# A change to a kernel

A Trainium2 kernel in raw Bass. Each change is traced through the code before it is run; then its result is given, and at the end why.

## The inputs

From the reference program:

~~~python
D_MODEL = 1024
BATCH = 1
SEQ = 512
DEPTH = 2
CHUNK = 64
N_MIXERS = 2
N_A = (DEPTH + 1) // 2
N_B = DEPTH // 2
D_RNN = D_MODEL
RG_BLOCKS = 4
RG_BW = D_RNN // RG_BLOCKS
CONV_W = 4
RG_C = 8.0
SB_HEADS = 16
SB_HEAD_DIM = D_MODEL // SB_HEADS
Q_BLOCK = 128
D_FF = int(math.ceil(8 * D_MODEL / 3 / 256) * 256)
RMS_EPS = 1e-6
GRID_W = 64
HEAD_DIM = 64
BLOCK = 128
A_HEADS = 8
A_KV = 2
B_HEADS = 8
B_KV = 2
WINDOW = 128
C_HEADS = 16
NA_ROWS = 8
NA_COLS = 16
MEM_LEN = 256
M_HEADS = 4
M_HEAD_DIM = 128
MEM_W = M_HEADS * M_HEAD_DIM
REL_BUCKETS = 32
REL_MAX_DIST = 128
ROPE_THETA = 10000.0
EPS = 1e-6
MIX_EVEN = A_HEADS * HEAD_DIM + B_HEADS * HEAD_DIM + MEM_W
MIX_ODD = C_HEADS * HEAD_DIM + MEM_W
SPLIT_EVEN = [A_HEADS * HEAD_DIM, A_KV * HEAD_DIM, A_KV * HEAD_DIM,
              B_HEADS * HEAD_DIM, B_KV * HEAD_DIM, B_KV * HEAD_DIM,
              MEM_W, MIX_EVEN]
IN_EVEN = sum(SPLIT_EVEN)
IN_ODD = sum(SPLIT_ODD)
N_EVEN = (DEPTH + 1) // 2
def setup_inputs(seed=0):
    out = dict(first_inputs(seed))
    for name, value in second_inputs(seed + 1).items():
        if name != "x":
            out[name + "_2"] = value
    return out
def setup_inputs(seed=0):
    import zlib
    import numpy as np
    out = dict(_drawn_inputs(seed))
    spreads = {}
    factors = {'norm_mix_g': 3.058,
     'norm_ffn_g': 2.798,
     'a_b_r': 8.0,
     'a_b_i': 8.0,
     'final_g': 2.829,
     'norm_gain_2': 5.211,
     'mem_norm_gain_2': 8.0,
     'q_norm_a_2': 8.0,
     'k_norm_a_2': 8.0,
     'sink_b_2': 8.0,
     'rel_bias_2': 3.503}
    for name, (base, spread) in spreads.items():
        noise = np.random.default_rng([zlib.crc32(name.encode()), seed]).standard_normal(out[name].shape)
        drawn = base * np.exp(spread * noise) if base else spread * noise
        out[name] = __import__('jax').numpy.asarray(drawn.astype(out[name].dtype))
    for name, factor in factors.items():
        out[name] = (out[name] * factor).astype(out[name].dtype)
    return out
~~~

## The kernel

This version passes the check below. Parts that the changes do not touch are left out, as marked.

~~~python
import math
from contextlib import ExitStack
import numpy as np
import concourse.bass as bass
from concourse import mybir
ACT = mybir.ActivationFunctionType
ALU = mybir.AluOpType
AX = mybir.AxisListType
F32 = mybir.dt.float32
F32R = mybir.dt.float32r
P = 128
S = 512
D = 1024
KD = D // P
# ... lines 15 to 49 left out
def wait(eng, sem, value):
    if not isinstance(value, int) or value > 0:
        eng.wait_ge(sem, value)
STICK, GQA, WIN, MEMA, NBR = "stick", "gqa", "win", "mem", "nbr"
# ... lines 54 to 66 left out
NORMS = {n: i for i, n in enumerate(("mem", "mix0", "ffn0", "mix1", "ffn1", "final", "even", "odd", "final2"))}
SQUARES = {n: 8 * (i if i < NORMS["even"] else i - 1) for n, i in NORMS.items()}
# ... lines 69 to 94 left out
def program(nc, a):
    with ExitStack() as ctx:
        def sb(name, shape, dt=F32):
            return ctx.enter_context(nc.sbuf_tensor(name, shape, dt))
        def sem(name):
            return ctx.enter_context(nc.semaphore(name))
        def dram(name, shape):
            return nc.dram_tensor(name, shape, F32, kind="Internal").ap()
        X = sb("X", [P, KD, S])
# ... lines 104 to 112 left out
        ones = sb("ones", [P, P])
        sq = sb("sq", [P, 2, S])
        acc = sb("acc", [P, S])
        rstd = sb("rstd", [P, S])
        warm = sb("warm", [P, 1])
        root_col = sb("root_col", [P, 2, 8])
        gs = sb("gs", [P, 2 * S + 4])
        rt = sb("rt", [P, S])
# ... lines 121 to 143 left out
        PT = part(6144, 2, 4 * S)
# ... lines 145 to 147 left out
        beta = [scr[:, 10240:11264], sq.rearrange("p a b -> p (a b)")]
# ... lines 149 to 152 left out
        Em = [[Em0[:, 0, :], Em0[:, 1, :]], [sq.rearrange("p a b -> p (a b)")[:, 0:8 * 112],
# ... lines 154 to 157 left out
        yt, xr, rf = acc, gx, rm
        ring = [QT[:, 0, :], QT[:, 1, :], sq[:, 0, :], sq[:, 1, :]]
# ... lines 160 to 162 left out
        ps = [ctx.enter_context(nc.psum_tensor(f"ps{i}", [P, S], F32)) for i in range(2)]
        sc, tr = (ctx.enter_context(nc.psum_tensor(n, [P, 2, S], F32)) for n in ("sc", "tr"))
# ... lines 165 to 168 left out
        w_in = [sem("w_in0"), sem("w_in1")]
        w_hi, w_lo = sem("w_hi"), sem("w_lo")
        w_used = sem("w_used")
        taken = sem("taken")
        mem_in, v_in, k_in = [sem("mem_in0"), sem("mem_in1")], sem("v_in"), sem("k_in")
        x_in = [sem(f"x_in{m}") for m in range(KD)]
        c_in, rope_in, rel_in = sem("c_in"), sem("rope_in"), sem("rel_in")
        sq_ok, acc_ok = sem("sq_ok"), sem("acc_ok")
        ms_ok, std_ok, rc_ok, rs_ok, bc_ok = (sem(n) for n in ("ms_ok", "std_ok", "rc_ok", "rs_ok", "bc_ok"))
        sg_ok, sg2_ok, acc2_ok = sem("sg_ok"), sem("sg2_ok"), sem("acc2_ok")
        prod_ok = sem("prod_ok")
        hh_ok, h_ok, r_ok = sem("hh_ok"), sem("h_ok"), sem("r_ok")
        xr_ok, gfe_ok, th_ok = sem("xr_ok"), sem("gfe_ok"), sem("th_ok")
        s_gate, gs_ok, qs_ok = sem("s_gate"), sem("gs_ok"), sem("qs_ok")
        x_ok, xf_ok = sem("x_ok"), sem("xf_ok")
        s_silu, s_prod = sem("s_silu"), sem("s_prod")
        yh_ok, y_ok = sem("yh_ok"), sem("y_ok")
        lam_e, lam_ok, dv = sem("lam_e"), sem("lam_ok"), sem("dv")
        xe_ok, ge_ok, xc_ok, ri_mm = sem("xe_ok"), sem("ge_ok"), sem("xc_ok"), sem("ri_mm")
        ri_ok, at_ok, m2_ok, mult_ok = sem("ri_ok"), sem("at_ok"), sem("m2_ok"), sem("mult_ok")
        yr_ok, wri_in, a_ok, pad_ok = sem("yr_ok"), sem("wri_in"), sem("a_ok"), sem("pad_ok")
        t_s, t_nm, t_e, t_p, t_t, t_pt = (sem(n) for n in ("t_s", "t_nm", "t_e", "t_p", "t_t", "t_pt"))
        t_in, t_nr = sem("t_in"), sem("t_nr")
        t_av = sem("t_av")
        v_tp, v_ok = sem("v_tp"), sem("v_ok")
        sb_ok, yt_ok = sem("sb_ok"), sem("yt_ok")
        one_ok = sem("one_ok")
        qa_ms, qa_std, qa_rc, qa_rs, qa_bc, qa_qn, qa_sw, qa_t, q_ok, k_ok = (
            sem(n) for n in ("qa_ms", "qa_std", "qa_rc", "qa_rs", "qa_bc", "qa_qn", "qa_sw", "qa_t", "q_ok", "k_ok"))
        ka_own, kb_ok, rf_ok, ns_ok = sem("ka_own"), sem("kb_ok"), sem("rf_ok"), sem("ns_ok")
        rel_mm, rel_ok, rel_st = sem("rel_mm"), sem("rel_ok"), sem("rel_st")
        ew_in, en_in = [sem("ew_in0"), sem("ew_in1")], [sem("en_in0"), sem("en_in1")]
# ... lines 201 to 206 stand in the diff
        @block.sync
        def _(sp):
            def load(u, slot, src):
                wait(sp, w_lo, u - 1)
                sp.dma_start(Wr[:, slot, 0:src.shape[1]], src).then_inc(w_in[slot], 16)
            sp.dma_start(vec[:, :], a["vec"]).then_inc(v_in, 16)
            for pos, row in enumerate(HEAD):
                load(pos, pos % 2, a["w8"][row])
                if pos < 2:
                    ms = slice(4 * pos, 4 * pos + 4)
                    sp.dma_start(memX[:, ms, :], a["mem"][:, ms, :]).then_inc(mem_in[pos], 16)
                if 3 <= pos < 11:
                    sp.dma_start(X[:, pos - 3, :], a["x"][:, pos - 3, :]).then_inc(x_in[pos - 3], 16)
            row0 = {}
            for name, kc, n in STREAM:
# ... lines 222 to 225 left out
                if name == "even_in":
                    for j in range(n):
                        load(u0 + j, j % 2, w[row + EVEN_ROWS[j]])
                    continue
# ... lines 230 to 237 stand in the diff
        def _(pool):
            for dst, src in ((ident[:, :], "ident"), (ones[:, :], "ones")):
                pool.dma_start(dst, a[src]).then_inc(c_in, 16)
            pool.wait_ge(mem_in[1], 16)
# ... lines 242 to 255 left out
            for i in range(12):
                m = i - 3
                if 1 <= m < KD:
                    pool.wait_ge(sq_ok, SQUARES["mix0"] + m + 1)
                    pool.wait_ge(acc_ok, SQUARES["mix0"] + m)
                    pool.tensor_tensor(acc[:, :], acc[:, :], sq[:, m % 2, :], ALU.add).then_inc(acc_ok, 1)
# ... lines 262 to 295 left out
            def mask_bias(i, hp, par):
# ... lines 297 to 300 left out
                for lo, hi, off in ((16, 48, 0), (0, 48, 32), (0, 32, 80)):
                    w = hi - lo
                    n = w // 16
                    pool.tensor_tensor(Em[par][hp][:, 8 * off:8 * (off + w)].rearrange("p (n k c) -> p n k c", n=n, k=8),
                                       e3[:, :, lo:hi].rearrange("p k (n c) -> p n k c", n=n),
                                       nmask[:, off:off + w].rearrange("p (n c) -> p n c", n=n).unsqueeze(2)
                                       .to_broadcast([P, n, 8, 16]), ALU.add).then_inc(em_ok, 1)
# ... lines 308 to 316 left out
            for hp in range(2):
                mask_bias(0, hp, 0)
            pool.wait_ge(acc_ok, SQUARES["odd"] + KD)
            with pool.Fori(0, 3) as it:
                next_bias(2 * it + 1, 1)
# ... lines 322 to 327 stand in the diff
                hi, lo = Wh[:, slot, k * P:(k + 1) * P], Wl[:, slot, k * P:(k + 1) * P]
                pe.matmul(bank[:, 0:n], hi, rh[:, k, :], start=(k == 0), stop=False)
                pe.matmul(bank[:, 0:n], hi, rl[:, k, :], start=False, stop=False)
                return pe.matmul(bank[:, 0:n], lo, rh[:, k, :], start=False, stop=(k == kc - 1))
            def unit(u, slot, bank, kc=KD, rh=Hh, rl=Hl, n=S, ready=None, after=None):
                pe.wait_ge(w_lo, u + 1)
                for k in range(kc):
                    if ready:
                        pe.wait_ge(ready[0], ready[1] + k + 1)
                    mm = products(slot, bank, k, kc, rh, rl, n)
                    if k == kc - 1:
                        mm.then_inc(w_used, 1)
                    if after and k in after:
                        after[k]()
            def first_units(u, banks, norm):
                if norm in AFTER:
                    pe.wait_ge(x_ok, X0[AFTER[norm]] + 7)
                unit(u, 0, banks[0], ready=(h_ok, SPLITS[norm]), after={6: lambda: mean_square(norm, later=True)})
                if norm in AFTER:
                    pe.wait_ge(x_ok, X0[AFTER[norm]] + 8)
                unit(u + 1, 1, banks[1], after={3: lambda: spread(norm)})
            def mean_square(name, n=S, later=False):
                pe.wait_ge(acc_ok, SQUARES[name] + 8)
                if NORMS[name] == 0:
                    pe.wait_ge(c_in, 2 * 16)
                for c in range(n // P):
                    mm = pe.matmul(ps[6][:, c:c + 1], acc[:, c * P:(c + 1) * P], ones[:, 0:1], start=True, stop=True)
                mm.then_inc(ms_ok, 1)
                if not later:
                    spread(name, n)
            def spread(name, n=S, diag=rstd, bank=ps[6]):
                for c in range(n // P):
                    pe.wait_ge(rs_ok, ROOTS[name] + c + 1)
                    mm = pe.matmul(bank[:, c * P:(c + 1) * P], ones[:, :], diag[:, c * P:(c + 1) * P],
                                   start=True, stop=True)
                mm.then_inc(bc_ok, 1)
# ... lines 364 to 373 left out
            def begin(name, m, k0, k1):
                u, kc = UNIT0[name] + m, OUT_KC[name]
                if k0 == 0:
                    pe.wait_ge(w_lo, u + 1)
                for k in range(k0, k1):
                    pe.wait_ge(y_ok, OUT_Y[name] + k + 1)
                    mm = products(m, ps[m], k, kc, Yh, Yl, S)
                    if k == kc - 1:
                        mm.then_inc(w_used, 1)
# ... lines 383 to 397 left out
            def transpose_v(vt, n, bank=ps[7]):
                for c in range(n):
                    mm = pe.transpose(bank[:, c * P:(c + 1) * P], vt[:, c * P:(c + 1) * P], ident[:, :])
                mm.then_inc(v_tp, 1)
            def scores(kind, g, par, t, grp=0, first=False, queries=None):
# ... lines 403 to 411 left out
                for c0, c1 in zip(cuts, cuts[1:]):
                    for h in range(2):
                        lo, hi = 64 * h, 64 * h + 64
                        keys = {GQA: KT[lo:hi, grp, c0:c1], WIN: KT2[lo:hi, grp, c0:c1]}.get(kind, KT[lo:hi, par, c0:c1])
                        mm = pe.matmul(sc[:, h, c0 - k0:c1 - k0], queries[lo:hi, b * P:(b + 1) * P], keys,
                                       start=True, stop=True)
                        if c1 == k1:
                            mm.then_inc(t_s, 1)
            def turn(kind, g, t):
                pe.wait_ge(t_p, g + 2)
                wait(pe, t_pt, g)
                for h in range(2):
                    for n in range(len(key_chunks(kind, block_of(kind, t)))):
                        mm = pe.transpose(tr[:, h, n * P:(n + 1) * P], Pb[:, 2 * (t % 2) + h, n * P:(n + 1) * P], ident[:, :])
                mm.then_inc(t_t, 2)
# ... lines 427 to 430 left out
            def mem_turn(g, j):
                pe.wait_ge(t_p, g + 1)
                wait(pe, t_pt, g - 1)
                for n in range(2):
                    mm = pe.transpose(tr[:, j % 2, n * P:(n + 1) * P], Pb[:, j % 4, n * P:(n + 1) * P], ident[:, :])
                mm.then_inc(t_t, 1)
            def values(g, par, h, o):
# ... lines 438 to 440 left out
                for c in range(2):
                    mm = pe.matmul(ps[6][:, :], memVa[:, c, m * P:(m + 1) * P], PT[:, h, c * S:(c + 1) * S],
                                   start=(c == 0), stop=(c == 1), skip_group_check=True)
                mm.then_inc(t_av, 1)
            def values_pair(kind, g, par, o, grp, v_need):
# ... lines 446 to 448 left out
                for c in range(4):
                    q0, q1 = query_range(kind, c)
                    for h in range(2):
                        vb, off = {STICK: (par, h), NBR: (par, h), GQA: (0, grp), WIN: (1, grp)}[kind]
                        mm = pe.matmul(ps[6][64 * h:64 * h + 64, q0:q1],
                                       Vn[:, vb, c * P + 64 * off:c * P + 64 * off + 64], PT[:, h, c * S + q0:c * S + q1],
                                       start=(c == 0), stop=(c == 3), skip_group_check=True)
                        if c == 3:
                            mm.then_inc(t_av, 1)
            def pump(j, nu, u0, t0, slot0):
                for x in range(j * nu, (j + 1) * nu):
# ... lines 460 to 463 left out
                    mm = products((slot0 + q) % 2, ps[(slot0 + q) % 2], k, KD, Hh, Hl, S)
                    if k == 7:
                        mm.then_inc(w_used, 1)
# ... lines 467 to 484 left out
            def gates(n):
# ... lines 486 to 490 left out
                for t in range(4):
                    for k in range(2):
                        mm = pe.matmul(ps[4 + t][:, :], wri[:, t // 2, k, (t % 2) * P:(t % 2 + 1) * P], xc[:, k, :],
                                       start=(k == 0), stop=(k == 1))
                    mm.then_inc(ri_mm, 1)
            for n in range(RB):
                for q in range(4):
# ... lines 498 to 503 left out
                    if n == 0 and q == 0:
                        unit(u0, 0, ps[0], ready=(h_ok, SPLITS["mix0"]),
                             after={1: lambda: mean_square("mix0", later=True), 6: lambda: spread("mix0")})
# ... lines 507 to 524 left out
            begin("rg_out", 0, 0, 6)
            turn_mem(15)
            begin("rg_out", 1, 0, 4)
            begin("rg_out", 0, 6, 8)
            begin("rg_out", 1, 4, 8)
# ... lines 530 to 537 left out
            def pairs8(seg, kind, name, nu, nv0):
                g0, o0, ub, tb = STEP0[seg], OUT0[seg], UNIT0[name], TAKEN0[name]
                pe.wait_ge(taken, tb)
                first_units(ub, ps, "mix1" if kind == STICK else "odd")
                plain_units(name, 2, 1)
                def pair(i, par, first, last):
                    n_pump = (0 if kind == STICK else 1) if last else nu
# ... lines 545 to 547 left out
                    for t in range(4):
# ... lines 549 to 552 left out
                        pumped(2 * t)
                        if t == 0:
                            pe.wait_ge(taken, nu * i + (tb + 3))
                            wait(pe, v_ok, i + nv0)
                            transpose_v(VT[:, par, :], 4)
# ... lines 558 to 566 stand in the diff
                    pair(2 * it + 1, 1, False, False)
                    pair(2 * it + 2, 0, False, False)
# ... lines 569 to 581 stand in the diff
                pe.wait_ge(taken, TAKEN0[name] + first_q - 1)
                u = UNIT0[name] + first_q
                pe.wait_ge(w_lo, u + 1)
                for k in range(8):
                    mm = products(u % 2, ps[u % 2], k, KD, Hh, Hl, S)
                    if k == 5:
                        turn(kind, g - 2, 3)
                mm.then_inc(w_used, 1)
                values_pair(kind, g - 1, 1, o, grp, v_need)
            def mem_heads(seg, name, first_q, out):
# ... lines 592 to 617 left out
                begin(out, 0, 0, 3)
                mem_turn(g0 + 14, 6)
                begin(out, 0, 3, 6)
                mem_turn(g0 + 15, 7)
                begin(out, 0, 6, 8)
                values(g0 + 15, 1, 1, OUT0[seg] + 3)
                pe.wait_ge(taken, TAKEN0[name] + first_q + 8)
                begin(out, 0, 8, 10)
                begin(out, 1, 0, 5)
                begin(out, 0, 10, 12)
                begin(out, 1, 5, 12)
            pairs8("stick", STICK, "sb_qkv", 3, 8)
            out_proj("sb_out", KD, Y0["sb"])
            ffn(1)
            def two_mean_squares():
                mean_square("final", later=True)
                pe.wait_ge(acc2_ok, KD)
                for c in range(4):
                    mm = pe.matmul(ps[7][:, c:c + 1], sg[:, c * P:(c + 1) * P], ones[:, 0:1], start=True, stop=True)
                mm.then_inc(ms_ok, 1)
            ub, tb = UNIT0["even_in"], TAKEN0["even_in"]
            pe.wait_ge(k_in, 48)
            def head_mean(r):
                pe.wait_ge(qs_ok, r + 1)
                for c in range(4):
                    mm = pe.matmul(ps[7][:, 8 * r + 2 * c:8 * r + 2 * c + 2], Pb[:, 2 + r % 2, c * P:(c + 1) * P],
                                   blk_mean[:, 0:P:DH], start=True, stop=True)
                mm.then_inc(qa_ms, 1)
            def head_spread(r, diag=rstd, bank=ps[7]):
                pe.wait_ge(qa_rs, r + 1)
                for c in range(4):
                    mm = pe.matmul(bank[:, c * P:(c + 1) * P], diag[:, c * P:(c + 1) * P], ident[:, :],
                                   start=True, stop=True)
                mm.then_inc(qa_bc, 1)
# ... lines 652 to 657 left out
            spread("final", diag=gx, bank=ps[7])
# ... lines 659 to 665 left out
            def spread_query():
                pe.wait_ge(rf_ok, 1)
                head_spread(1, acc, ps[6])
# ... lines 669 to 671 left out
            unit(ub + 2, 0, ps[2], after={2: lambda: spread("even"), 5: first_means, 7: lambda: head_mean(1)})
# ... lines 673 to 708 left out
            g = STEP0["mem0"]
            end_pair(WIN, g, OUT0["gqa"] + 7, 1, 18, "even_in", 23)
            mem_heads("mem0", "even_in", 20, "even_out")
            out_proj("even_out", MIXC, Y0["even"])
# ... lines 713 to 719 stand in the diff
                if kc == 0:
                    return
                act.wait_ge(w_in[slot], 8 * (u - slot) + 16)
                wait(act, w_used, u - 1)
                act.activation(Wh[:, slot, 0:kc * P], Wr[:, slot, 0:kc * P], ACT.Copy).then_inc(w_hi, 1)
            def square(norm, m, src, n=S):
                wait(act, acc_ok, SQUARES[norm] + m - 1)
                act.activation(sq[:, m % 2, 0:n], src, ACT.Square).then_inc(sq_ok, 1)
            def root(norm, n=S):
                act.wait_ge(ms_ok, NORMS[norm] + 1)
                act.activation(root_col[:, 0, 0:n // P], ps[6][:, 0:n // P], ACT.Sqrt, bias=v_col("eps"),
                               scale=1.0 / D).then_inc(std_ok, 1)
            def row_scale(norm, dst=rt, bank=ps[6], n=S):
                act.wait_ge(bc_ok, NORMS[norm] + 1)
                act.activation(dst[:, 0:n], bank[:, 0:n], ACT.Copy).then_inc(r_ok, 1)
            def chunk_hi(dst, src, gain):
                act.activation(dst, src, ACT.Copy, scale=gain).then_inc(hh_ok, 1)
            def out_proj(name, norm):
                u0, x0 = UNIT0[name], X0[name]
                for m in range(KD):
                    split(u0 + m + 2, m % 2, kc_of(u0 + m + 2))
                    if norm and m == 0:
                        act.activation(warm[:, :], v_col("eps"), ACT.Sqrt)
                    if norm:
                        act.wait_ge(x_ok, x0 + m + 1)
                        if norm == "final":
                            act.wait_ge(gfe_ok, 1)
                            chunk_hi(Hh[:, m, :], X[:, m, :], gfe[:, m:m + 1])
# ... lines 748 to 753 stand in the diff
            def ffn_in(name, chunks, p0, ybase, begun=False):
                u0 = UNIT0[name]
                def body(c, par, kc0, kc1):
                    split(2 * c + u0, 0, kc0)
                    act.wait_ge(s_gate, c + p0)
                    act.activation(sq[:, par, :], sq[:, par, :], ACT.Silu).then_inc(s_silu, 1)
                    split(2 * c + (u0 + 1), 1, kc1)
                    act.wait_ge(s_prod, c + p0)
                    act.activation(Yh[:, c - 1, :], ht[:, par, :], ACT.Copy).then_inc(yh_ok, 1)
# ... lines 763 to 767 left out
            def ffn(layer, norm):
                p0, y0 = 22 * layer, Y0[f"ffn{layer}"]
                root(f"ffn{layer}")
# ... lines 771 to 775 left out
                out_proj(f"down{layer}b", norm)
            def exps(kind, g, t, i=0):
                w = P * len(key_chunks(kind, block_of(kind, t)))
                if kind == STICK:
                    act.wait_ge(t_s, g + 2)
                    wait(act, t_p, g - 2)
                    for dst, scale in ((beta, DH ** -0.5), (keep, -DH ** -0.5)):
                        ins = act.activation(dst[t % 2][:, 0:2 * w].rearrange("p (h w) -> p h w", h=2), sc[:, :, 0:w],
                                             ACT.Sigmoid, scale=scale)
                    ins.then_inc(t_e, 2)
                    return
                for h in range(2):
                    j, x = 2 * t + h, 2 * (t % 2) + h
                    if kind == GQA:
                        act.wait_ge(t_nm, NM0["gqa"] + (g - STEP0["gqa"]) + 2)
                        wait(act, t_t, g - 2)
                        act.activation(Pb[:, x, 0:w], sc[:, h, 0:w], ACT.Exp, bias=stat[:, 1, j:j + 1], scale=DH ** -0.5,
# ... lines 793 to 795 left out
                    if kind == WIN:
                        act.activation(stat[:, 4, j:j + 1], v_col("sink", 2 * i + h), ACT.Exp, bias=stat[:, 1, j:j + 1])
                    act.activation(Pb[:, x, 0:w], Pb[:, x, 0:w], ACT.Exp, bias=stat[:, 1, j:j + 1], scale=-1.0,
                                   accum_out=stat[:, 2, j:j + 1]).then_inc(t_e, 1)
            def copy_t(kind, g, t):
# ... lines 801 to 804 left out
                act.activation(PT.rearrange("p h (c q) -> p h c q", c=4)[:, :, cs[0]:cs[0] + n, b * P:(b + 1) * P],
                               tr[:, :, 0:n * P].rearrange("p h (c q) -> p h c q", c=n), ACT.Copy).then_inc(t_pt, 2)
            def mem_exps(seg, g, j):
                act.wait_ge(t_nm, NM0[seg] + (g - STEP0[seg]) + 1)
                wait(act, t_t, g - 3)
                act.activation(Pb[:, j % 4, 0:MEM], sc[:, j % 2, 0:MEM], ACT.Exp, bias=stat[:, 1, j:j + 1],
                               scale=P ** -0.5, accum_out=stat[:, 2, j:j + 1]).then_inc(t_e, 1)
            def mem_copy_t(g, j):
                b = j % 4
                act.wait_ge(t_t, g + 1)
                act.activation(PT[:, j // 4, :].rearrange("p (c q) -> p c q", c=4)[:, 0:2, b * P:(b + 1) * P],
                               tr[:, j % 2, 0:MEM].rearrange("p (c q) -> p c q", c=2), ACT.Copy).then_inc(t_pt, 1)
            def y_hi(o, chunk):
                act.wait_ge(yt_ok, o + 1)
                act.activation(Yh[:, chunk, :], yt[:, :], ACT.Copy).then_inc(yh_ok, 1)
            def copy_v(nv, par, bank=ps[7]):
# ... lines 821 to 832 stand in the diff
                square("mem", m, memX[:, m, :], MEM)
            split(3, 1, KD)
            root("mem", MEM)
            split(4, 0, KD)
            row_scale("mem", rm, n=MEM)
            def store_v(i):
                act.wait_ge(v_tp, (i - 3) if i < 8 else (i - 7))
                wait(act, m_st[i % 4], 16 * (i // 4))
                act.activation(memO[:, i % 4, :], ps[7 if i < 12 else 6 + i % 2][:, 0:MEM], ACT.Copy)                    .then_inc(v_ok, 1)
            for i in range(3, 12):
                split(i + 2, i % 2, KD)
                if i < 11:
                    act.wait_ge(x_in[i - 3], 16)
                    chunk_hi(Hh[:, i - 3, :], X[:, i - 3, :], v_col("mix0", i - 3))
                    square("mix0", i - 3, X[:, i - 3, :])
                if 5 <= i <= 8:
                    store_v(i - 1)
            root("mix0")
            row_scale("mix0")
            u0 = UNIT0["rg_in"]
            def rg_hi(n):
                for q in range(2):
                    act.wait_ge(yr_ok, 2 * n + q + 1)
                    act.activation(Yh[:, 2 * n + q, :], yr[:, q, :], ACT.Copy).then_inc(yh_ok, 1)
            def rg_decay(n, between=None):
                act.wait_ge(ri_ok, 4 * n + 4)
                act.wait_ge(lam_ok, 2)
                for q in range(2):
                    if q and between:
                        between()
                    act.activation(ga[:, q, :], gr[:, q, :], ACT.Exp, scale=lt[:, 6, 2 * n + q:2 * n + q + 1]).then_inc(a_ok, 1)
                    act.activation(gt[:, q, :], gr[:, q, :], ACT.Tanh, scale=lt[:, 7, 2 * n + q:2 * n + q + 1]).then_inc(a_ok, 1)
                act.wait_ge(a_ok, 4 * n + 4)
                act.activation(a2, ga, ACT.Square).then_inc(at_ok, 1)
            def rg_root(n):
                act.wait_ge(m2_ok, n + 1)
                act.activation(gt, gt, ACT.Sqrt).then_inc(mult_ok, 1)
            for n in range(RB):
                for q in range(2):
                    split(u0 + 4 * n + q + 2, q, KD)
                if n == 0:
                    act.wait_ge(lam_ok, 1)
                    act.activation(lt[:, 1, :], lt[:, 0, :], ACT.Exp, scale=-1.0).then_inc(lam_e, 1)
# ... lines 876 to 881 left out
                for t in range(4):
                    act.wait_ge(ri_mm, 4 * n + t + 1)
                    act.activation((gr, gi)[t // 2][:, t % 2, :], ps[4 + t][:, :], ACT.Sigmoid,
                                   bias=v_col(("b_r", "b_i")[t // 2], 2 * n + t % 2)).then_inc(ri_ok, 1)
# ... lines 886 to 911 left out
            def pairs8(seg, kind, name, nu, nv0, tags, y0):
                g0, o0, ub, tb = STEP0[seg], OUT0[seg], UNIT0[name], TAKEN0[name]
                norm = "mix1" if kind == STICK else "odd"
# ... lines 915 to 917 left out
                if kind == NBR:
                    act.activation(rf[:, :], ps[6][:, :], ACT.Copy, scale=DH ** -0.5).then_inc(rf_ok, 1)
# ... lines 920 to 983 left out
            out_proj("sb_out", "ffn1")
            ffn(1, "final")
            root("final")
            act.wait_ge(prod_ok, 2)
            act.activation(root_col[:, 0, 4:8], root_col[:, 0, 4:8], ACT.Sqrt, bias=v_col("eps"), scale=1.0 / D)\
                .then_inc(std_ok, 1)
            def head_roots(r0, r1):
                act.wait_ge(qa_ms, r1)
                act.activation(head_col[:, r0:r1, :], ps[7][:, 8 * r0:8 * r1].rearrange("p (r c) -> p r c", c=8), ACT.Sqrt,
                               bias=v_col("eps")).then_inc(qa_std, 1)
            def other_half(kt, grp):
                own, other = 64 * grp, 64 - 64 * grp
                return act.activation(kt[other:other + 64, grp, :], kt[own:own + 64, grp, :], ACT.Copy)
# ... lines 997 to 1002 left out
            act.wait_ge(bc_ok, NORMS["even"] + 1)
            act.activation(rf[:, :], ps[6][:, :], ACT.Copy).then_inc(rf_ok, 1)
# ... lines 1005 to 1049 left out
            y_hi(OUT0["mem0"] - 1, 7)
            mem_heads("mem0", "even_in", 20, 0)
            out_proj("even_out", "odd")
            pairs8("nbr", NBR, "odd_in", 4, 18, ("qn", "kn", "vn", "gate"), Y0["odd"])
            split(UNIT0["odd_in"] + 33, 1, KD)
# ... lines 1055 to 1061 stand in the diff
                if kc == 0:
                    return
                dve.wait_ge(w_hi, u + 1)
                w = slice(0, kc * P)
                dve.tensor_tensor(Wl[:, slot, w], Wr[:, slot, w], Wh[:, slot, w].bitcast(F32), ALU.subtract).then_inc(w_lo, 1)
            def add_square(norm, m, n=S):
                base = SQUARES[norm] + m
                dve.wait_ge(sq_ok, base + 1)
                if m == 0:
                    dve.tensor_copy(acc[:, 0:n], sq[:, 0, 0:n]).then_inc(acc_ok, 1)
                else:
                    dve.wait_ge(acc_ok, base)
                    dve.tensor_tensor(acc[:, 0:n], acc[:, 0:n], sq[:, m % 2, 0:n], ALU.add).then_inc(acc_ok, 1)
            def add_scaled(m):
# ... lines 1076 to 1078 left out
                else:
                    dve.wait_ge(acc2_ok, m)
                    dve.tensor_tensor(sg[:, :], sg[:, :], ht[:, m % 2, :], ALU.add).then_inc(acc2_ok, 1)
            def inverse_root(norm, n=S):
                dve.wait_ge(std_ok, NORMS[norm] + 1)
                dve.reciprocal(root_col[:, 1, 0:n // P], root_col[:, 0, 0:n // P]).then_inc(rc_ok, 1)
                dve.wait_ge(rc_ok, NORMS[norm] + 1)
                for c in range(n // P):
                    dve.tensor_scalar(rstd[:, c * P:(c + 1) * P], ident[:, :], root_col[:, 1, c:c + 1], None, ALU.mult)\
                        .then_inc(rs_ok, 1)
# ... lines 1089 to 1106 stand in the diff
                u0, x0, b0 = UNIT0[name], X0[name], OUT_BANK[name]
                for m in range(KD):
                    dve.wait_ge(w_used, u0 + m + 1)
                    if name in DOWNS:
                        wait(dve, x_ok, x0 + m)
                        dve.tensor_tensor(xr[:, :], ps[b0 + m % 2][:, :], rt[:, :], ALU.mult).then_inc(xr_ok, 1)
                        dve.wait_ge(xr_ok, DOWNS[name] + m + 1)
                        dve.tensor_tensor(X[:, m, :], X[:, m, :], xr[:, :], ALU.add).then_inc(x_ok, 1)
                    else:
                        if name == "even_out":
                            if m == 0:
                                dve.wait_ge(rf_ok, 1)
                            dve.scalar_tensor_tensor(X[:, m, :], X[:, m, :], v_col("final", m), rf[:, :],
                                                     ALU.mult, ALU.mult).then_inc(xf_ok, 1)
                            dve.wait_ge(xf_ok, m + 1)
                        dve.tensor_tensor(X[:, m, :], X[:, m, :], ps[b0 + m % 2][:, :], ALU.add).then_inc(x_ok, 1)
                    split(u0 + m + 2, m % 2, kc_of(u0 + m + 2))
                    if nrm:
                        norm_lo(nrm, m)
            def ffn_in(name, chunks, p0, y0, begun=False):
                u0 = UNIT0[name]
                def body(c, par, kc0, kc1):
                    dve.wait_ge(w_used, 2 * c + (u0 - 1))
                    dve.tensor_tensor(sq[:, par, :], ps[par][:, :], rt[:, :], ALU.mult).then_inc(s_gate, 1)
# ... lines 1131 to 1134 left out
                    dve.tensor_tensor(ht[:, par, :], sq[:, par, :], ps[2 + par][:, :], ALU.mult).then_inc(s_prod, 1)
# ... lines 1136 to 1144 left out
            def ffn(layer, nrm):
                p0, y0 = 22 * layer, Y0[f"ffn{layer}"]
                inverse_root(f"ffn{layer}")
# ... lines 1148 to 1152 left out
                out_proj(f"down{layer}b", nrm)
            def before_exp(kind, g, t, i=0, par=0):
                b = block_of(kind, t)
                w = P * len(key_chunks(kind, b))
                if kind == STICK:
# ... lines 1158 to 1160 left out
                    dve.tensor_tensor(both[:, :, w - P:w], both[:, :, w - P:w],
                                      below.unsqueeze(1).to_broadcast([P, 2, P]), ALU.mult).then_inc(t_in, 2)
# ... lines 1163 to 1174 left out
                if kind == GQA:
                    inner = IN0["gqa"] + (g - STEP0["gqa"])
                    two = slice(2 * t, 2 * t + 2)
                    dve.tensor_reduce(stat[:, 0, two], sc[:, :, 0:w], AX.X, ALU.max).then_inc(t_in, 2)
# ... lines 1179 to 1182 left out
                for h in range(2):
                    j, x = 2 * t + h, 2 * (t % 2) + h
                    if kind == WIN:
                        off = {0: P}.get(b, 0)
                        bias, least = Ew[:, 2 * (i % 2) + h, off:off + w], nsink[:, 2 * i + h:2 * i + h + 1]
                    else:
                        off = (0, 32, 32, 80)[b]
                        bias, least = Em[par][h][:, 8 * off:8 * off + w], 3e38
                    dve.tensor_tensor_reduce(Pb[:, x, 0:w], sc[:, h, 0:w], bias, -1.0, least, ALU.add, ALU.min,
                                             stat[:, 1, j:j + 1]).then_inc(sb_ok, 1)
            def after_exp(kind, g, t):
                if kind == STICK:
# ... lines 1195 to 1200 left out
                if kind == WIN:
                    dve.tensor_tensor(stat[:, 2, two], stat[:, 2, two], stat[:, 4, two], ALU.add).then_inc(t_nr, 2)
# ... lines 1203 to 1208 left out
            def mem_before_exp(seg, g, j):
                inner = IN0[seg] + (g - STEP0[seg])
                dve.wait_ge(t_s, g + 1)
                dve.tensor_reduce(stat[:, 0, j:j + 1], sc[:, j % 2, 0:MEM], AX.X, ALU.max).then_inc(t_in, 1)
# ... lines 1213 to 1221 left out
            def mixed(kind, heads_done, gate_t, y_done):
                if gate_t is not None:
                    dve.wait_ge(th_ok, y_done + (1 - Y0["even"]))
                    dve.scalar_tensor_tensor(sg[:, :], sg[:, :], 1.0, gx[:, :], ALU.add, ALU.mult).then_inc(sg_ok, 1)
# ... lines 1226 to 1236 left out
                elif kind == STICK:
                    dve.tensor_copy(yt[:, :], ps[6][:, :]).then_inc(yt_ok, 1)
                else:
                    dve.tensor_tensor(yt[:, :], ps[6][:, :], sg[:, :], ALU.mult).then_inc(yt_ok, 1)
            def y_lo(chunk, count):
# ... lines 1242 to 1251 stand in the diff
                add_square("mem", m, MEM)
            split(3, 1, KD)
            dve.wait_ge(c_in, 2 * 16)
            inverse_root("mem", MEM)
# ... lines 1256 to 1268 left out
            for i in range(3, 12):
                split(i + 2, i % 2, KD)
                take_mem(i, i % 4)
                if i < 11:
                    m = i - 3
                    chunk_lo(Hl[:, m, :], X[:, m, :], v_col("mix0", m), Hh[:, m, :], SPLITS["mix0"] + m + 1)
                if i == 3:
                    add_square("mix0", 0)
            inverse_root("mix0")
# ... lines 1278 to 1286 left out
            def decay_rates():
                dve.wait_ge(lam_e, 1)
                link(dve.tensor_scalar(lt[:, 2, :], lt[:, 1, :], 2.0, None, ALU.add))
# ... lines 1290 to 1293 left out
                for d in (13, 11, 9, 7, 5, 3):
                    link(dve.scalar_tensor_tensor(lt[:, 3, :], lt[:, 3, :], 1.0 / d, lt[:, 2, :], ALU.add, ALU.mult))
                link(dve.scalar_tensor_tensor(lt[:, 3, :], lt[:, 3, :], 1.0, lt[:, 1, :], ALU.add, ALU.mult))
                link(dve.tensor_scalar(lt[:, 4, :], lam, 0.0, 8.0, ALU.min, ALU.mult))
                link(dve.scalar_tensor_tensor(lt[:, 6, :], lt[:, 3, :], -16.0, lt[:, 4, :], ALU.mult, ALU.add))
# ... lines 1299 to 1304 left out
            def conv(n, q):
                dve.wait_ge(w_used, u0 + 4 * n + q + 1)
                dve.tensor_tensor(xp[:, q, 3:3 + S], ps[q][:, :], rt[:, :], ALU.mult).then_inc(xe_ok, 1)
# ... lines 1308 to 1310 left out
                link(dve.tensor_scalar(xc[:, q, :], xp[:, q, 3:3 + S], v_col("conv_w", 24 + c), v_col("conv_b", c),
                                       ALU.mult, ALU.add))
                for tap in (2, 1, 0):
                    ins = dve.scalar_tensor_tensor(xc[:, q, :], xp[:, q, tap:tap + S], v_col("conv_w", 8 * tap + c),
                                                   xc[:, q, :], ALU.mult, ALU.add)
# ... lines 1316 to 1323 left out
            def rg_square(n):
                dve.wait_ge(at_ok, n + 1)
                dve.scalar_tensor_tensor(gt, a2, 1.0, gt, ALU.add, ALU.mult).then_inc(m2_ok, 1)
# ... lines 1327 to 1338 left out
            def rg_gate(n, q):
                dve.wait_ge(w_used, u0 + 4 * n + q + 3)
                wait(dve, yr_ok, 2 * n)
                dve.tensor_tensor(ge[:, q, :], ps[2 + q][:, :], rt[:, :], ALU.mult).then_inc(gs_ok, 1)
# ... lines 1343 to 1370 left out
            def take(tag, u, slot, par=0, prior=0):
                dve.wait_ge(w_used, u + 1)
                bank = ps[slot][:, :]
                if tag == "gate":
                    wait(dve, sg_ok, prior)
                    dve.scalar_tensor_tensor(gx[:, :], bank, 0.5, rt[:, :], ALU.mult, ALU.mult).then_inc(taken, 1)
                elif tag in ("q", "k", "v"):
                    dst = {"q": QT, "k": KT, "v": VT}[tag][:, par, :]
                    dve.tensor_tensor(dst, bank, rt[:, :], ALU.mult).then_inc(taken, 1)
                elif tag == "mq":
                    dve.tensor_tensor(ring[par], bank, rt[:, :], ALU.mult).then_inc(taken, 1)
# ... lines 1382 to 1386 left out
                elif tag in ("kn", "vn"):
                    dve.tensor_tensor((KT if tag == "kn" else VT)[:, par, :].rearrange("p (g r c) -> p g r c", g=4, r=GR),
                                      bank.rearrange("p (r g c) -> p g r c", g=4, r=GR),
                                      rt[:, :].rearrange("p (r g c) -> p g r c", g=4, r=GR), ALU.mult).then_inc(taken, 1)
# ... lines 1391 to 1400 left out
                elif tag == "raw":
                    dve.tensor_tensor(raw[par], bank, rt[:, :], ALU.mult).then_inc(taken, 1)
            def pairs8(seg, kind, name, nu, y0, tags):
                g0, o0, ub, tb = STEP0[seg], OUT0[seg], UNIT0[name], TAKEN0[name]
                norm = "mix1" if kind == STICK else "odd"
                inverse_root(norm)
                split(ub + 2, 0, KD)
                dve.wait_ge(r_ok, SCALES[norm])
# ... lines 1409 to 1446 left out
            def mem_heads(seg, name, first_q, y0):
                g0, o0, ub = STEP0[seg], OUT0[seg], UNIT0[name]
                for q in range(4):
# ... lines 1450 to 1453 left out
                    dve.tensor_tensor((QT, KT2)[q // 2][:, q % 2, :], ps[u % 2][:, :], rt[:, :], ALU.mult).then_inc(taken, 1)
# ... lines 1455 to 1487 left out
            dve.wait_ge(std_ok, NORMS["final"] + 1)
            dve.reciprocal(root_col[:, 1, 0:4], root_col[:, 0, 0:4]).then_inc(rc_ok, 1)
            dve.wait_ge(rc_ok, NORMS["final"] + 1)
            dve.wait_ge(ms_ok, NORMS["even"] + 1)
            dve.tensor_tensor(root_col[:, 0, 4:8], ps[7][:, 0:4], root_col[:, 1, 0:4], ALU.mult).then_inc(prod_ok, 1)
            dve.wait_ge(prod_ok, 1)
            dve.tensor_tensor(root_col[:, 0, 4:8], root_col[:, 0, 4:8], root_col[:, 1, 0:4], ALU.mult).then_inc(prod_ok, 1)
            dve.wait_ge(std_ok, NORMS["even"] + 1)
            dve.reciprocal(root_col[:, 1, 4:8], root_col[:, 0, 4:8]).then_inc(rc_ok, 1)
            dve.wait_ge(rc_ok, NORMS["even"] + 1)
            dve.tensor_tensor(root_col[:, 1, 4:8], root_col[:, 1, 4:8], root_col[:, 1, 0:4], ALU.mult).then_inc(prod_ok, 1)
# ... lines 1499 to 1509 left out
            def expand(r, dst=rstd):
                dve.tensor_copy(dst[:, :].rearrange("p (n d) -> p n d", d=DH),
                                head_col[:, r, :].unsqueeze(2).to_broadcast([P, 8, DH])).then_inc(qa_rs, 1)
            def normalize(r, gain, bank=ps[7]):
# ... lines 1514 to 1516 left out
                dve.scalar_tensor_tensor(turned[r][0], raw[r], v_col(gain), bank[:, :], ALU.mult, ALU.mult).then_inc(qa_qn, 1)
# ... lines 1518 to 1523 left out
            def rotate_other(r, bank=ps[7]):
# ... lines 1525 to 1529 left out
                if r:
                    dve.tensor_tensor(raw[r], cosine, n, ALU.add).then_inc(q_ok, 1)
# ... lines 1532 to 1543 left out
            dve.tensor_tensor(relv, ps[5][0:8, :], band, ALU.add).then_inc(rel_ok, 1)
            take("v", ub + 2, 2)
            dve.wait_ge(bc_ok, NORMS["even"] + 1)
            head_inverse(0, 2, 1)
            expand(0)
            expand(1, acc)
# ... lines 1550 to 1603 left out
            out_proj("even_out", "odd")
            pairs8("nbr", NBR, "odd_in", 4, Y0["odd"], ("qn", "kn", "vn", "gate"))
            split(UNIT0["odd_in"] + 33, 1, KD)
            mixed(NBR, STEP0["mem1"] // 4, TAKEN0["odd_in"] + 32, Y0["odd"] + 7)
# ... lines 1608 to 1614 stand in the diff
    t = {"ident": np.eye(P, dtype=f), "ones": np.ones((P, P), f)}
    blk = np.where(p // DH == c // DH, f(1.0 / DH), f(0))
    swp = (p == (c ^ 16)).astype(f)
    t["consts"] = np.stack([blk, swp, (c < p).astype(f)], axis=1)
# ... lines 1619 to 1643 left out
def kernel(**inputs):
# ... lines 1645 to 1667 left out
    by_name = {"mem": np.concatenate(mem), "rg_in": w_in[rg], "rg_out": units(x["a_w_out"][0]),
               "sb_qkv": interleave(qkv[0:8], qkv[8:16], qkv[16:24]), "sb_out": units(x["b_w_out"][0]),
# ... lines 1670 to 1683 left out
    vec = {"mix0": cols(x["norm_mix_g"][0]), "mix1": cols(x["norm_mix_g"][1]), "ffn0": cols(x["norm_ffn_g"][0]),
           "ffn1": cols(x["norm_ffn_g"][1]), "final": cols(x["final_g"]), "even": cols(x["norm_gain_2"][0]),
           "odd": cols(x["norm_gain_2"][1]), "memg": cols(x["mem_norm_gain_2"]), "final2": cols(x["final_norm_gain_2"]),
# ... lines 1687 to 1704 left out
~~~

## The check

Each version is built for the chip and then run in the instruction-level simulator with its race detector on. The run must end, and the outputs must be finite and agree with the reference within bounds. A version can fail by a data race, a semaphore race, a deadlock, NaN or inf, wrong values, a read of memory that it has not written, or a refusal by the build. The simulator fills memory that was never written with NaN and refuses most reads of bytes that still belong to an earlier tile.

## Change 1, to the kernel above

~~~diff
--- before.py
+++ after.py
@@ -201,6 +201,7 @@
         em_ok = sem("em_ok")
         m_st = [sem(f"m_st{i}") for i in range(4)]
         m_in, fin = sem("m_in"), sem("fin")
+        ms2_ok, sum_ok, xg_ok, rfin_ok, xp_ok = sem("ms2_ok"), sem("sum_ok"), sem("xg_ok"), sem("rfin_ok"), sem("xp_ok")
         block = ctx.enter_context(nc.Block())
         def v_col(name, i=0):
             return vec[:, VEC[name] + i:VEC[name] + i + 1]
@@ -230,8 +231,11 @@
                 with sp.Fori(0, n // 2) as it:
                     for slot in range(2):
                         load(2 * it + (u0 + slot), slot, w[2 * it + (row + slot)])
-            for m in range(KD):
-                sp.wait_ge(xf_ok, 8 + m + 1)
+            for m in (0, 1, 6, 2, 3, 7, 4, 5):
+                if m < 6:
+                    sp.wait_ge(xf_ok, 8 + m // 2 + 1)
+                else:
+                    sp.wait_ge(xp_ok, m - 5)
                 sp.dma_start(a["out"][m], X[:, m, :]).then_inc(fin, 16)
             sp.wait_ge(fin, 16 * KD)
         @block.gpsimd
@@ -322,6 +326,10 @@
                 next_bias(2 * it + 2, 0)
             next_bias(7, 1)
             load_mem(1, "mem1", 8 + 8 + 2 + 8)
+            for m in (6, 7):
+                pool.wait_ge(xg_ok, m + 1)
+                pool.wait_ge(rfin_ok, 1)
+                pool.tensor_tensor(X[:, m, :], X[:, m, :], rt[:, :], ALU.mult).then_inc(xp_ok, 1)
         @block.tensor
         def _(pe):
             def products(slot, bank, k, kc, rh, rl, n, first_k=0):
@@ -558,9 +566,11 @@
                         if t == 1 and not first:
                             values_pair(kind, g - 3, 1 - par, i + (o0 - 1), 0, i + nv0)
                         if last and kind == STICK and t:
-                            begin("sb_out", 0, 2 * t - 2, 2 * t)
+                            begin("sb_out", *((0, 2, 4), (0, 4, 6), (1, 0, 2))[t - 1])
                         if not (first and t == 0):
                             turn(kind, g - 2, (t - 1) % 4)
+                        if last and kind == STICK and t == 0:
+                            begin("sb_out", 0, 0, 2)
                         pumped(2 * t + 1)
                 pair(0, 0, True, False)
                 with pe.Fori(0, 3) as it:
@@ -569,13 +579,14 @@
                 pair(7, 1, False, True)
                 g = g0 + 64
                 if kind == STICK:
+                    begin("sb_out", 1, 2, 3)
                     begin("sb_out", 0, 6, 7)
                     turn(kind, g - 2, 3)
-                    begin("sb_out", 1, 0, 1)
+                    begin("sb_out", 1, 3, 4)
                     values_pair(kind, g - 1, 1, o0 + 7, 0, nv0 + 8)
-                    begin("sb_out", 1, 1, 4)
+                    begin("sb_out", 1, 4, 7)
                     begin("sb_out", 0, 7, 8)
-                    begin("sb_out", 1, 4, 8)
+                    begin("sb_out", 1, 7, 8)
                 else:
                     end_pair(kind, g, o0 + 7, 0, nv0 + 8, name, 32)
             def end_pair(kind, g, o, grp, v_need, name, first_q):
@@ -713,7 +724,15 @@
             pairs8("nbr", NBR, "odd_in", 4, 18)
             mem_heads("mem1", "odd_in", 32, "odd_out")
             out_proj("odd_out", MIXC, Y0["odd"])
-            mean_square("final2")
+            pe.wait_ge(acc_ok, SQUARES["final2"] + KD - 1)
+            for c in range(4):
+                mm = pe.matmul(ps[7][:, c:c + 1], acc[:, c * P:(c + 1) * P], ones[:, 0:1], start=True, stop=True)
+            mm.then_inc(ms2_ok, 1)
+            pe.wait_ge(sq_ok, SQUARES["final2"] + KD)
+            for c in range(4):
+                mm = pe.matmul(ps[6][:, c:c + 1], sq[:, 1, c * P:(c + 1) * P], ones[:, 0:1], start=True, stop=True)
+            mm.then_inc(ms_ok, 1)
+            spread("final2")
         @block.scalar
         def _(act):
             def split(u, slot, kc):
@@ -748,6 +767,9 @@
                         elif norm != "final2":
                             chunk_hi(Hh[:, m, :], X[:, m, :], v_col(norm, m))
                         square(norm, m, X[:, m, :])
+                        if norm == "final2" and m < KD - 1:
+                            act.wait_ge(sq_ok, SQUARES[norm] + m + 1)
+                            act.activation(X[:, m, :], X[:, m, :], ACT.Copy, scale=v_col("final2", m)).then_inc(xg_ok, 1)
                         if norm == "final":
                             wait(act, acc2_ok, m - 1)
                             act.activation(ht[:, m % 2, :], X[:, m, :], ACT.Square, scale=v_col("final", m)).then_inc(sg2_ok, 1)
@@ -821,12 +843,13 @@
                 act.wait_ge(v_tp, nv)
                 act.activation(Vn[:, par, :], bank[:, :], ACT.Copy).then_inc(v_ok, 1)
             split(0, 0, KD)
-            split(1, 1, KD)
             act.wait_ge(v_in, 16)
-            act.activation(warm[:, :], v_col("eps"), ACT.Sqrt)
             for m in range(KD):
                 act.wait_ge(mem_in[m // 4], 16)
                 chunk_hi(memHh[:, m, :], memX[:, m, :], v_col("memg", m))
+                if m == 3:
+                    split(1, 1, KD)
+            act.activation(warm[:, :], v_col("eps"), ACT.Sqrt)
             for m in range(KD):
                 if m == 4:
                     split(2, 0, KD)
@@ -1055,7 +1078,11 @@
             y_hi(OUT0["mem1"] - 1, 7)
             mem_heads("mem1", "odd_in", 32, 0)
             out_proj("odd_out", "final2")
-            root("final2")
+            act.wait_ge(sum_ok, 2)
+            act.activation(root_col[:, 0, 0:4], root_col[:, 1, 0:4], ACT.Sqrt, bias=v_col("eps"), scale=1.0 / D).then_inc(std_ok, 1)
+            act.activation(X[:, KD - 1, :], X[:, KD - 1, :], ACT.Copy, scale=v_col("final2", KD - 1)).then_inc(xg_ok, 1)
+            act.wait_ge(bc_ok, NORMS["final2"] + 1)
+            act.activation(rt[:, :], ps[6][:, :], ACT.Copy).then_inc(rfin_ok, 1)
         @block.vector
         def _(dve):
             def split(u, slot, kc):
@@ -1089,18 +1116,25 @@
             def chunk_lo(dst, src, gain, hi, count):
                 dve.wait_ge(hh_ok, count)
                 dve.scalar_tensor_tensor(dst, src, gain, hi.bitcast(F32), ALU.mult, ALU.subtract).then_inc(h_ok, 1)
-            def final_norm(name, gain, xf0):
-                inverse_root(name)
-                dve.wait_ge(bc_ok, NORMS[name] + 1)
-                for m in range(KD):
-                    dve.scalar_tensor_tensor(X[:, m, :], X[:, m, :], v_col(gain, m), ps[6][:, :],
-                                             ALU.mult, ALU.mult).then_inc(xf_ok, 1)
+            def final_norm():
+                dve.wait_ge(ms2_ok, 1)
+                dve.tensor_copy(root_col[:, 0, 4:8], ps[7][:, 0:4]).then_inc(sum_ok, 1)
+                dve.wait_ge(sum_ok, 1)
+                dve.wait_ge(ms_ok, NORMS["final2"] + 1)
+                dve.tensor_tensor(root_col[:, 1, 0:4], ps[6][:, 0:4], root_col[:, 0, 4:8], ALU.add).then_inc(sum_ok, 1)
+                inverse_root("final2")
+                dve.wait_ge(rfin_ok, 1)
+                dve.wait_ge(xg_ok, KD - 2)
+                for m in range(0, 6, 2):
+                    dve.tensor_tensor(X[:, m:m + 2, :], X[:, m:m + 2, :], rt[:, :].unsqueeze(1).to_broadcast([P, 2, S]),
+                                      ALU.mult).then_inc(xf_ok, 1)
             def norm_lo(nrm, m):
                 if nrm == "final":
                     chunk_lo(Hl[:, m, :], X[:, m, :], gfe[:, m:m + 1], Hh[:, m, :], SPLITS["even"] + m + 1)
                 elif nrm != "final2":
                     chunk_lo(Hl[:, m, :], X[:, m, :], v_col(nrm, m), Hh[:, m, :], SPLITS[nrm] + m + 1)
-                add_square(nrm, m)
+                if nrm != "final2" or m < KD - 1:
+                    add_square(nrm, m)
                 if nrm == "final":
                     add_scaled(m)
             def out_proj(name, nrm):
@@ -1242,10 +1276,11 @@
                 dve.wait_ge(yh_ok, count)
                 dve.tensor_tensor(Yl[:, chunk, :], yt[:, :], Yh[:, chunk, :].bitcast(F32), ALU.subtract).then_inc(y_ok, 1)
             split(0, 0, KD)
-            split(1, 1, KD)
             dve.wait_ge(v_in, 16)
             for m in range(KD):
                 chunk_lo(memHl[:, m, :], memX[:, m, :], v_col("memg", m), memHh[:, m, :], m + 1)
+                if m == 3:
+                    split(1, 1, KD)
             for m in range(KD):
                 if m == 4:
                     split(2, 0, KD)
@@ -1608,7 +1643,7 @@
             y_lo(7, Y0["odd"] + 8)
             mem_heads("mem1", "odd_in", 32, Y0["odd"])
             out_proj("odd_out", "final2")
-            final_norm("final2", "final2", 8)
+            final_norm()
 def tables():
     f = np.float32
     p, c = np.arange(P)[:, None], np.arange(P)[None, :]
~~~

### Trace

1. Hunks in order.
 - Semaphores: adds `ms2_ok`, `sum_ok`, `xg_ok`, `rfin_ok`, `xp_ok`.
 - SP: stores X chunks in order 0,1,6,2,3,7,4,5, on `xf_ok` or `xp_ok`.
 - Pool: multiplies X chunks 6 and 7 by `rt`.
 - PE, stick: last-pair `begin("sb_out", ...)` pieces move earlier and are resliced (ps[0], ps[1], `y_ok`, `w_lo`).
 - PE, end: the sum of squares is split in two, chunks 0-6 from `acc` into ps[7] and chunk 7 from `sq[:,1]` into ps[6], then `spread`.
 - ACT `out_proj`: X scaled in place by the final2 gain.
 - ACT and DVE start: `split(1,1)` moves after memory chunk 3, and `warm` moves later.
 - ACT tail: square root from `root_col[:,1,0:4]`, X chunk 7 scaled, `rt` filled.
 - DVE: new `final_norm`, and `add_square` skipped for final2 m=7.

2. Semaphore budget. The printed names come to roughly 100, plus five. The Trainium skill's overview gives 256 on the core, of which some are reserved, so there is likely room.

3. Start. Could moving `split(1,1)` deadlock? SP issues load 0, memX 0-3, load 1 (`wait(sp, w_lo, 0)` is no wait), memX 4-7, then load 2 on `w_lo` 1. ACT chunks 0-3 need only `mem_in[0]`, and split 1 then needs `w_in[1]` at 16, which SP issued without waiting. DVE takes chunks 0-3 on `hh_ok` 1-4, then `w_hi` 2, then chunk 4. Both engines keep the same relative order, so no cycle forms. PE unit 0 needs `w_lo` 1 and `h_ok` counts; unit 1 needs `w_lo` 2, which still arrives. `warm` reads `vec` after `v_in` 16.

4. Stick, product coverage. Unit 0: t=0 (0,2), t=1 (2,4), t=2 (4,6), then after the loop 6 and 7. Unit 1: t=3 (0,2), then 2, 3, 4-6, 7. Every k appears once and in order. `start=(k == 0)` falls on the first piece in each bank. `w_used` increments at k=7 of unit 0, then at k=7 of unit 1, so order is kept.

5. Are ps[0] and ps[1] free at pair 7 t=0? In that pair `n_pump` is 0, and `pe.wait_ge(taken, nu * i + (tb + 3))` gives 3*7+3 = 24 units taken, which is all of them. `begin(0,0,2)` stands after that wait, so both banks are drained.

6. Can the earlier waits starve? Chunk 5 of Y is needed at t=2. In the old code `begin("sb_out", 0, 6, 7)` waited for chunk 6 before `turn(kind, g - 2, 3)` of the tail. Values of pair 6 are issued at pair 7 t=1, so that chunk needed nothing beyond the end of pair 7's loop. Shifted back one pair, chunk 5 needs nothing beyond the end of pair 6. Unit 1 weights need `w_lo` for sb_qkv-relative unit 25, whose slot is free once unit 23 is used, in pair 6. The ACT and DVE placement of that split is in left-out lines. Nothing printed shows a dependence on a later turn.

7. Final2 counts. `SQUARES["final2"]` = 8*7 = 56. Squares bring `sq_ok` from 56 to 64, and `add_square` for m=0..6 brings `acc_ok` to 63. PE waits 56+7 = 63: met. Square m=7 waits `acc_ok` 62, meaning add 5, the last reader of `sq[:,1]`, is done. PE waits `sq_ok` 64 before reading `sq[:,1]`: m=7 is odd, so that is the right slot. Sum of 0-6 plus 7 equals the old sum.

8. Do ps[7] and ps[6] collide with a reader? ps[7] was last used by the V transposes, whose ACT copy is ordered by `v_ok` before the values. `odd_out` uses ps[0] and ps[1], as `begin` shows. ps[6] held values whose reads precede the Y waits. DVE reads ps[7] after `ms2_ok` 1 and ps[6] after `ms_ok` 9 (eight earlier norms plus one). `spread` overwrites ps[6] only after `rs_ok`, downstream of `std_ok` 9 and `sum_ok` 2, thus after DVE's read. The PSUM page of the Trainium skill makes bank by quadrant the guard unit, and these waits guard whole banks.

9. `root_col`. DVE copies into `[:,0,4:8]` (`sum_ok` 1), waits on itself, and adds into `[:,1,0:4]` (`sum_ok` 2) with one PSUM operand and one SBUF operand, which is legal. ACT reads `[:,1,0:4]` and writes `[:,0,0:4]`. DVE's reciprocal overwrites `[:,1,0:4]` only after `std_ok` 9. The self-waits matter because the VectorE page says the drain does not protect a same-engine read-after-write, and both are present. The formula is sqrt(sum/D + eps), as before.

10. X scaled in place by ACT. Does anyone still need unscaled X? `norm_lo` skips `chunk_lo` for final2, and the square is finished because ACT waits `sq_ok` 56+m+1. Chunk 7 has no such wait, but `sum_ok` 2 follows `ms_ok` 9, which follows PE's `sq_ok` 64, so it is ordered too. `xg_ok` runs 1..7 in the loop and reaches 8 at the tail.

11. `rt` rewritten by ACT after `bc_ok` 9. Its last DVE readers precede the `rs_ok` increments that PE waited on, so write-after-read is ordered. `rfin_ok` 1 gates both consumers.

12. Final multiplies. DVE waits `xg_ok` 6 (chunks 0-5 scaled) and handles pairs 0-1, 2-3, 4-5; `xf_ok` goes 8 to 9, 10, 11. SP waits 8+m//2+1, which is 9,9,10,10,11,11. Pool waits `xg_ok` 7, then 8, and produces `xp_ok` 1, 2; SP waits m-5 = 1, 2. Shapes are [P,2,512] against a broadcast `rt` and [P,512] against `rt`. Pool touches SBUF only. DVE and Pool write disjoint chunks. All eight stores count into `fin` 128.

13. Tail deadlock? The chain is PE `ms2_ok` and `ms_ok`, DVE `sum_ok`, ACT `std_ok`, DVE `rs_ok`, PE `bc_ok`, ACT `rfin_ok`, then DVE and Pool, then SP. Each engine's program order follows it, and ACT issues the chunk 7 scale before waiting on `bc_ok`. No cycle.

14. Weighing. No printed line yields a fault. The riskiest new access is PE's read of `sq[:,1]` with its result in ps[6], closed by `pe.wait_ge(sq_ok, SQUARES["final2"] + KD)` and `dve.wait_ge(ms_ok, NORMS["final2"] + 1)`. The residual doubt is the unseen place of the weight split that `begin("sb_out", 1, 0, 2)` now awaits earlier. The forecast is a pass.

Verdict before the run: it passes the check (chance of passing: 87 in 100).

### Result

The version passed the check. It also gave the right result on a Trainium2 chip.

## Why change 1 passed

A near version failed with a data race:

~~~text
RaceCondition: Single-core race (core 0)
READ(root_col) without proper synchronization with prior op WRITE(root_col) which is DVE instruction #1694, but this READ is only synchronized with DVE instructions through #1693.
Prior Instruction I-12975 : DVE TensorTensor wait:S[sum_ok]>=1 out=[dt.float32@root_col_set+8:[[16, 128], [1, 4]]] in=[dt.float32@ps6_set:[[512, 128], [1, 4]], dt.float32@root_col_set+4:[[16, 128], [1, 4]]] op=AluOpType.add  update:S[sum_ok]++1
[cut]
~~~

From that version to this one (the hunks that bear on the fault; one other is left out):

~~~diff
--- before.py
+++ after.py
@@ -1078,5 +1079,5 @@
             mem_heads("mem1", "odd_in", 32, 0)
             out_proj("odd_out", "final2")
-            act.wait_ge(sum_ok, 1)
+            act.wait_ge(sum_ok, 2)
             act.activation(root_col[:, 0, 0:4], root_col[:, 1, 0:4], ACT.Sqrt, bias=v_col("eps"), scale=1.0 / D).then_inc(std_ok, 1)
             act.activation(X[:, KD - 1, :], X[:, KD - 1, :], ACT.Copy, scale=v_col("final2", KD - 1)).then_inc(xg_ok, 1)
@@ -1117,13 +1118,14 @@
                 dve.scalar_tensor_tensor(dst, src, gain, hi.bitcast(F32), ALU.mult, ALU.subtract).then_inc(h_ok, 1)
             def final_norm():
+                dve.wait_ge(ms2_ok, 1)
+                dve.tensor_copy(root_col[:, 0, 4:8], ps[7][:, 0:4]).then_inc(sum_ok, 1)
+                dve.wait_ge(sum_ok, 1)
                 dve.wait_ge(ms_ok, NORMS["final2"] + 1)
-                dve.tensor_copy(root_col[:, 0, 4:8], ps[6][:, 4:8]).then_inc(sum_ok, 1)
-                dve.wait_ge(sum_ok, 1)
                 dve.tensor_tensor(root_col[:, 1, 0:4], ps[6][:, 0:4], root_col[:, 0, 4:8], ALU.add).then_inc(sum_ok, 1)
                 inverse_root("final2")
-                dve.wait_ge(bc_ok, NORMS["final2"] + 1)
+                dve.wait_ge(rfin_ok, 1)
                 dve.wait_ge(xg_ok, KD - 2)
                 for m in range(0, 6, 2):
-                    dve.tensor_tensor(X[:, m:m + 2, :], X[:, m:m + 2, :], ps[6][:, :].unsqueeze(1).to_broadcast([P, 2, S]),
+                    dve.tensor_tensor(X[:, m:m + 2, :], X[:, m:m + 2, :], rt[:, :].unsqueeze(1).to_broadcast([P, 2, S]),
                                       ALU.mult).then_inc(xf_ok, 1)
             def norm_lo(nrm, m):
~~~

The easiest place to break is the handoff of the final sum from DVE to ACT. `sum_ok` is raised twice, by the `tensor_copy` into `root_col[:, 0, 4:8]` and by the `tensor_tensor` that writes `root_col[:, 1, 0:4]`. ACT's Sqrt reads the second result. In this version `act.wait_ge(sum_ok, 2)` needs both increments, so the add is complete.

The near version had `act.wait_ge(sum_ok, 1)`, which the copy alone meets. Its message names the unordered write: DVE #1694, a TensorTensor waiting on `sum_ok>=1`, with output `root_col_set+8` over 4 columns. With 8 columns per row, offset 8 is `root_col[:, 1, 0:4]`. The read was ordered only through #1693, likely the copy. The printed part of the message does not name the reader. The code leaves only ACT's Sqrt: it is the one read of those columns between the add and the reciprocal that overwrites them, and `inverse_root` reads row 0 after `std_ok`.

The rule comes from the code and the message: where one semaphore counts several steps, the needed write among them, and nothing else orders the read, the wait must reach the count of the increment attached to that write.

The near version also let DVE read `ps[6]` after `bc_ok`, as ACT's copy to `rt` did. The Trainium skill's PSUM page counts simultaneous reads by two engines of one bank and quadrant as a collision. Here `dve.wait_ge(rfin_ok, 1)` and the read of `rt` remove that. The near version's run stopped at the `root_col` race, and no run shown reports a collision on `ps[6]`.

The trace in hindsight. The forecast was right. Step 9 decided it: it placed the add's `sum_ok` 2 before ACT's read of `[:,1,0:4]`, and step 8 used the same count. The recount agrees: copy 1, add 2, ACT waits 2. Steps 11 and 12 put both consumers of `rt` behind `rfin_ok`. Step 6 rested partly on the unseen place of the weight split, and step 8 on `OUT_BANK` and other left-out lines for the last readers of `ps[7]` and `ps[6]`. The pass settles for the simulator that these cause no race or deadlock, and the chip run gave the right result.

To carry over. When one semaphore counts several steps of a short chain handed to another engine, match the consumer's wait to the increment on the very instruction that writes the bytes it reads. When a result is also copied out of a PSUM bank by another engine, check that the two reads of that bank are ordered.
